# A change to a kernel

A Trainium2 kernel in raw Bass. Each change is traced through the code before it is run; then its result is given, and at the end why.

## The inputs

From the reference program:

~~~python
D_MODEL = 1024
BATCH = 1
SEQ = 256
DEPTH = 1
RET_HEADS = 8
RET_DK = 64
RET_DV = 128
RET_CHUNK = 128
ROPE_BASE = 10000.0
SB_HEADS = 8
SB_DH = 64
SB_BLOCK = 128
PEER_HEADS = 8
N_KEYS = 128
N_EXPERTS = N_KEYS * N_KEYS
PEER_TOPK = 16
PEER_DKEY = 256
PEER_CHUNK = 128
EPS = 1e-6
RET_QK = RET_HEADS * RET_DK
RET_V = RET_HEADS * RET_DV
SB_W = SB_HEADS * SB_DH
IN_SIZES = (RET_QK, RET_QK, RET_V, RET_V, SB_W, SB_W, SB_W, D_MODEL, D_MODEL)
IN_WIDTH = sum(IN_SIZES)
D_MIX = D_MODEL
ATTN_HEADS = 8
ATTN_HD = 64
ATTN_W = ATTN_HEADS * ATTN_HD
MOBA_BLOCK = 256
MOBA_TOPK = 3
Q_BLOCK = 128
REC_HEADS = 4
REC_DK = 128
REC_DV = 128
REC_W = REC_HEADS * REC_DK
REC_VW = REC_HEADS * REC_DV
REC_CHUNK = 64
PEER_NKEYS = 128
PEER_N = PEER_NKEYS * PEER_NKEYS
PEER_TOKEN_BLOCK = 128
NORM_EPS = 1e-6
IN_WIDTHS = [ATTN_W, ATTN_W, ATTN_W, REC_W, REC_W, REC_VW, REC_VW]
IN_COLS = sum(IN_WIDTHS)
IN_SPLITS = [int(c) for c in np.cumsum(IN_WIDTHS)[:-1]]
def setup_inputs(seed=0):
    out = dict(first_inputs(seed))
    for name, value in second_inputs(seed + 1).items():
        if name != "x":
            out[name + "_2"] = value
    return out
def setup_inputs(seed=0):
    import zlib
    import numpy as np
    out = dict(_drawn_inputs(seed))
    spreads = {}
    factors = {'ret_q_norm': 3.087,
     'ret_k_norm': 3.537,
     'ret_group_norm': 3.331,
     'sb_q_norm': 4.626,
     'sb_k_norm': 4.966,
     'rec_norm_g_2': 3.239,
     'norm2_g_2': 5.721}
    for name, (base, spread) in spreads.items():
        noise = np.random.default_rng([zlib.crc32(name.encode()), seed]).standard_normal(out[name].shape)
        drawn = base * np.exp(spread * noise) if base else spread * noise
        out[name] = __import__('jax').numpy.asarray(drawn.astype(out[name].dtype))
    for name, factor in factors.items():
        out[name] = (out[name] * factor).astype(out[name].dtype)
    return out
~~~

## The kernel

This version passes the check below. Parts that the changes do not touch are left out, as marked.

~~~python
from contextlib import ExitStack
import numpy as np
import concourse.bass as bass
from concourse import mybir
P = 128
F32 = mybir.dt.float32
F16 = mybir.dt.float16
F32R = mybir.dt.float32r
U32 = mybir.dt.uint32
ALU = mybir.AluOpType
ACT = mybir.ActivationFunctionType
AX = mybir.AxisListType
D = 1024
S = 256
TT = S // P
KC = D // P
EPS = 1e-6
HEADS = 8
HD = 64
RDV = 128
REC_H = 4
TOPK = 16
NKEY = 128
SLOT = 1024
SC = 256
KH = SLOT // SC
HALVES = KC // KH
RING = 4
# ... lines 29 to 32 left out
def slots_of(groups):
    return [(n, o) for n, _, w in groups for o in range(0, w, SC)]
IN1_SLOTS, IN2_SLOTS = slots_of(IN1), slots_of(IN2)
N_EXP = NKEY * NKEY
E_TILES = N_EXP // P
ROUNDS = E_TILES // RING
Q_TILES = 2 * HEADS
HALF = NKEY // 2
HALF_ROUND = ROUNDS // 2
U_MID = 12
TOK = 8
GROUPS = S // TOK
GATE_SCALE = 2.0 ** 14
assert GROUPS == 2 * HALF_ROUND
POOL_PLACES, DVE_PLACES = (0, 2), (1, 3)
ORDER = [("in1", HALVES * len(IN1_SLOTS)), ("ret", HALVES * 4), ("sb", 4), ("out1", HALVES * 4), ("q1", Q_TILES),
         ("u1", E_TILES), ("v1", E_TILES), ("in2", HALVES * len(IN2_SLOTS)), ("out2", HALVES * 4), ("q2", Q_TILES),
         ("u2", E_TILES), ("v2", E_TILES)]
FIRST, N_SLOTS = {}, 0
# ... lines 52 to 55 left out
HEADNORM = (1, 3, 9, 11)
DVE_SPLITS = range(15, len(IN1_SLOTS))
# ... lines 58 to 110 left out
def block_program(nc, weights, const1, const2, gains, keys_in, x, out):
    with ExitStack() as ctx:
        def sb(name, shape, dt=F32):
            return ctx.enter_context(nc.sbuf_tensor(name, shape, dt))
        def over_at(name, base, at, shape, dt=F32):
            return nc.alloc_sbuf_tensor_at(name, shape, dt, offset=offset_of[base] + at)
        def sem(name):
            return ctx.enter_context(nc.semaphore(name))
        offset_of = {}
        def placed(name, shape, dt=F32):
            offset_of[name] = nc.sbuf_base
            return sb(name, shape, dt)
        ring = sb("ring", [P, RING, SLOT])
        whi = sb("whi", [P, RING, SLOT], F32R)
        wlo = sb("wlo", [P, RING, SLOT], F32R)
        act = placed("act", [P, NKEY, S])
        xres = sb("xres", [P, TT, D])
        hT = placed("hT", [P, KC, S])
        hhi = sb("hhi", [P, KC, S], F32R)
        hlo = over_at("hlo", "hT", 0, [P, KC, S], F32R)
        ident = sb("ident", [P, P])
        iota = sb("iota", [P, NKEY], F16)
        iota16 = sb("iota16", [P, TOPK])
        gcol = sb("gcol", [P, 4, KC])
        val = sb("val", [P, 2, TOPK])
        stat = sb("stat", [P, 8, 16])
        work = placed("work", [P, 5632])
        ps = ctx.enter_context(nc.psum_tensor("ps", [P, 8, 512], F32))
        scores = work[:, 0:2048].rearrange("p (b t c k) -> p b t c k", b=4, t=TT, c=2)
        qT = work[:, 2048:3072].rearrange("p (b c t) -> p b c t", b=2, c=2)
        cand = work[:, 3072:3840].rearrange("p (b k) -> p b k", b=3)
        idx = work[:, 3840:4352].rearrange("p (t h c k) -> p t h c k", t=TT, h=HEADS, c=2).bitcast(U32)
        top = work[:, 4352:4608].rearrange("p (t h k) -> p t h k", t=TT, h=HEADS)
        pos = work[:, 4608:4864].rearrange("p (t h k) -> p t h k", t=TT, h=HEADS).bitcast(U32)
        esel = work[:, 4864:5632].rearrange("p (t w h k) -> p t w h k", t=TT, w=3, h=HEADS)
        small = work[:, 2048:2816]
        idxf = small[:, 0:256].rearrange("p (h c k) -> p h c k", h=HEADS, c=2)
        posab = small[:, 256:512].rearrange("p (c h k) -> p c h k", c=2, h=HEADS).bitcast(U32)
        posf = small[:, 512:768].rearrange("p (c h k) -> p c h k", c=2, h=HEADS)
        half16 = work[:, 2048:4608].bitcast(F16)
        hot2 = half16[:, 0:2048].rearrange("p (b q k) -> p b q k", b=2, q=TOK)
# ... lines 152 to 157 left out
        def carve(at, *shape):
            n = int(np.prod(shape))
            names = "abcd"[:len(shape)]
            ap = flat[:, at:at + n]
            if len(shape) > 1:
                ap = ap.rearrange(f"p ({' '.join(names)}) -> p {' '.join(names)}",
                                  **{c: k for c, k in zip(names[1:], shape[1:])})
            return ap, at + n
        at = 0
        xs, at = carve(at, TT, D)
# ... lines 168 to 189 left out
        def col(n, *shape):
            nonlocal cc
            k = int(np.prod((n,) + shape))
            ap = c1[:, cc:cc + k]
            cc += k
            return ap
# ... lines 196 to 213 left out
        catT, at = carve(at, KC, S)
# ... lines 215 to 240 left out
        def mstat(h, k, t):
            return stat[:, 4, (h % 2) * 6 + 2 * k + t:(h % 2) * 6 + 2 * k + t + 1]
        def mstat2(h, k):
            return stat[:, 4, (h % 2) * 6 + 2 * k:(h % 2) * 6 + 2 * k + 2]
        def level(ap, l):
            h = 1 << (l - 1)
            if len(ap.shape) == 4:
                ap = ap.rearrange("p h t c -> p (h t c)")
            return ap.rearrange("p (n b) -> p n b", b=2 * h), h
# ... lines 250 to 252 left out
        left_ready = sem("left_ready")
# ... lines 254 to 258 left out
        keys2_in = sem("keys2_in")
        x_in = sem("x_in")
        out_done = sem("out_done")
        dve_step = sem("dve_step")
        act_step = sem("act_step")
        nsq = sem("norm_sums_ready")
        nvar = sem("norm_var_ready")
        nstd = sem("norm_std_ready")
        nxs = sem("norm_scaled_ready")
        nT = sem("norm_transposed")
        nout = sem("norm_out_ready")
        nfree = sem("norm_out_act")
        proj_copied = sem("proj_copied")
        hvar = sem("head_var_ready")
        hstd = sem("head_std_ready")
        hready = sem("head_ready")
        hTr = sem("head_transposed")
        hTc = sem("head_transposed_copied")
# ... lines 277 to 294 left out
        t_copied = sem("transposed_copied")
        ya_used = sem("branch_used")
        mix_ready = sem("mixed_ready")
        o_used = sem("out_proj_used")
# ... lines 299 to 321 left out
        peer = []
# ... lines 323 to 333 left out
        def bank(i, a=0, b=512):
            return ps[:, i, a:b]
        def row(w, at):
            return ps[:, 4 + w // 2, bass.ds((w % 2) * S + at, TOK)]
        LEFT = {n: 4 * i for i, n in enumerate(("in1", "ret", "mix", "q1", "in2", "cat", "q2"))}
        @block.sync
        def _(sp):
            def load(k, j):
                sp.dma_start(ring[:, j, :], weights[k * RING + j]).then_inc(slot_in[j], 16)
            for t in range(TT):
                sp.dma_start(xres[:, t, :], x[0, t * P:(t + 1) * P, :]).then_inc(x_in, 16)
            for j in range(RING):
                load(0, j)
            sp.dma_start(c1, const1).then_inc(const_in, 16)
            sp.dma_start(keys1[:, :, :], keys_in[0]).then_inc(const_in, 16)
            sp.dma_start(iota[:, :], gains["iota"]).then_inc(const_in, 16)
            sp.dma_start(iota16[:, :], gains["iota16"]).then_inc(const_in, 16)
            with sp.Fori(1, N_SLOTS // RING) as k:
                for j in range(RING):
                    sp.wait_ge(lo_ready[j], k)
                    load(k, j)
        @block.gpsimd
        def _(pool):
            def lows(first, end, places):
                with pool.Fori(first, end) as k:
                    for j in places:
                        pool.wait_ge(hi_ready[j], k + 1)
                        pool.tensor_tensor(wlo[:, j, :], ring[:, j, :], whi[:, j, :].bitcast(F32), ALU.subtract)\
                            .then_inc(lo_ready[j], 1)
            at = 0
            for b in (1, 2):
                first = FIRST[f"v{b}"] // RING + HALF_ROUND
                lows(at, first, range(RING))
                lows(first, first + HALF_ROUND, POOL_PLACES)
                at = first + HALF_ROUND
            assert at * RING == N_SLOTS or at < N_SLOTS // RING
            if at < N_SLOTS // RING:
                lows(at, N_SLOTS // RING, range(RING))
        N_TURN, N_CONST = 16 * 2, 16 * 4
        def tiles(ap):
            return ap.rearrange("p t (h c) -> p (t h) c", c=HD)
        @block.tensor
        def _(pe):
            def norm_transposes(k):
                pe.wait_ge(nxs, TT * (k + 1))
                for b in range(4):
                    for j in range(2):
                        for t in range(TT):
                            mm = pe.transpose(bank(b, j * S + t * P, j * S + (t + 1) * P),
                                              xs[:, t, (2 * b + j) * P:(2 * b + j + 1) * P], ident[:, :])
                    mm.then_inc(nT, 1)
            def turn16(src, k):
                for b in range(4):
                    for j in range(2):
                        for t in range(TT):
                            mm = pe.transpose(bank(b, j * S + t * P, j * S + (t + 1) * P), src(t, 2 * b + j),
                                              ident[:, :])
                    mm.then_inc(t_ready, 1)
            def split_product(dst, wide, narrow, start, stop):
                pe.matmul(dst, wide[0], narrow[0], start=start, stop=False, skip_group_check=True)
                pe.matmul(dst, wide[0], narrow[1], start=False, stop=False, skip_group_check=True)
                return pe.matmul(dst, wide[1], narrow[0], start=False, stop=stop, skip_group_check=True)
            def natural(lhs, i, u, wait, halves=HALVES, left=None):
                for half in range(halves):
# ... lines 398 to 401 left out
                    for t in range(TT):
                        for c in range(KH):
                            kc = half * KH + c
                            if left is not None and t == 0 and c % 2 == 0:
                                pe.wait_ge(left_ready, left + kc // 2 + 1)
                            mm = split_product(bank(4 + u % 2, t * SC, (t + 1) * SC),
                                               [l[:, kc, t * P:(t + 1) * P] for l in lhs],
# ... lines 409 to 411 left out
            def columns(i, u, wait, left=None):
                for half in range(HALVES):
# ... lines 414 to 417 left out
                    for t in range(2):
                        for c in range(KH):
                            kc = half * KH + c
                            if left is not None and t == 0 and c % 2 == 0:
                                pe.wait_ge(left_ready, left + kc // 2 + 1)
                            mm = split_product(bank(4 + u % 2, t * S, (t + 1) * S),
                                               [w[:, j, c * SC + t * P:c * SC + (t + 1) * P] for w in (whi, wlo)],
                                               (hhi[:, kc, :], hlo[:, kc, :]), kc + t == 0, half == HALVES - 1 and c == KH - 1)
                    mm.then_inc(slot_used, 1)
            H = (hhi, hlo)
            def rows(h):
                return slice(HD * (h % 2), HD * (h % 2) + HD)
# ... lines 430 to 581 left out
            def experts(b, keys):
                n = peer[b]
                first_q, first_u, first_v = FIRST[f"q{b + 1}"], FIRST[f"u{b + 1}"], FIRST[f"v{b + 1}"]
                def tile(j, dst, left=None):
                    for kc in range(KC):
                        if left is not None and kc % 2 == 0:
                            pe.wait_ge(left_ready, left + kc // 2 + 1)
                        c = slice(kc * P, (kc + 1) * P)
                        mm = split_product(dst, (whi[:, j, c], wlo[:, j, c]), (hhi[:, kc, :], hlo[:, kc, :]),
                                           kc == 0, kc == KC - 1)
                    mm.then_inc(slot_used, 1)
# ... lines 593 to 611 left out
                def gates(k, base, c):
                    pe.wait_ge(n["hot_ready"], k * 2 + (base + c + 1))
                    if not (isinstance(k, int) and k * 2 + base + c < 2):
                        pe.wait_ge(n["gates_used"], k * 2 + (base + c - 1))
                    for q in range(TOK):
                        for w in range(2):
                            mm = pe.matmul(bank(6 + c, q * HALF, (q + 1) * HALF), hot2[:, c, q, :],
                                           hot1[:, c, w, q, :], start=(q + w == 0), stop=(w == 1), skip_group_check=True)
                    mm.then_inc(n["gates_ready"], 1)
                def u_round(k, first=False, gated=False):
                    for j in range(RING):
                        pe.wait_ge(lo_ready[j], k + (first_u // RING + 1))
                        if j % 2 == 0 and not first:
                            pe.wait_ge(n["gelu_done"], k * 2 + (j // 2 - 1))
                        tile(j, bank(j // 2, (j % 2) * S, (j % 2 + 1) * S))
                        if gated and j % 2:
                            gates(k, -GROUPS, j // 2)
# ... lines 629 to 643 left out
                pe.wait_ge(n["gelu_done"], E_TILES // 2)
                def v_round(k, first=False, last=False, gated=False):
                    for j in range(RING):
                        pe.wait_ge(lo_ready[j], k + (first_v // RING + 1))
# ... lines 648 to 661 left out
                with pe.Fori(HALF_ROUND, ROUNDS - 1) as k:
                    v_round(k)
                v_round(ROUNDS - 1, last=True)
                pe.wait_ge(slot_used, first_v + E_TILES)
                pe.nop().then_inc(n["acc_ready"], 1)
            pe.wait_ge(turn_in, N_TURN)
            norm_transposes(0)
            pe.wait_ge(const_in, N_CONST)
            attention1()
            norm_transposes(1)
            experts(0, keys1)
            norm_transposes(2)
            attention2()
            norm_transposes(3)
            pe.wait_ge(keys2_in, 16)
            experts(1, keys2)
        @block.scalar
        def _(eng):
            steps = [0]
            def settle(ins):
                steps[0] += 1
                ins.then_inc(act_step, 1)
                eng.wait_ge(act_step, steps[0])
            def norm(k, sem_in, count):
                eng.wait_ge(sem_in, count)
                for t in range(TT):
                    eng.activation(xs[:, t, :], xres[:, t, :], ACT.Square, accum_out=stat[:, 0, t:t + 1])\
                       .then_inc(nsq, 1)
                if k == 0:
                    highs_to(1)
                eng.wait_ge(nvar, k + 1)
                eng.activation(stat[:, 2, 0:TT], stat[:, 1, 0:TT], ACT.Sqrt).then_inc(nstd, 1)
                if k == 0:
                    highs_to(RING)
                for b in (1, 3):
                    eng.wait_ge(nT, 4 * k + b + 1)
                    for j in range(2):
                        c = 2 * b + j
                        eng.activation(hhi[:, c, :], bank(b, j * S, (j + 1) * S), ACT.Copy, scale=gcol[:, k, c:c + 1])
                        eng.activation(hT[:, c, :], bank(b, j * S, (j + 1) * S), ACT.Copy, scale=gcol[:, k, c:c + 1])\
                           .then_inc(nfree, 1)
            split = [0]
            def highs_to(end):
                for m in range(split[0], end):
                    eng.wait_ge(slot_in[m % RING], 16 * (m // RING + 1))
                    if m >= RING:
                        eng.wait_ge(slot_used, m - RING + 1)
                    eng.activation(whi[:, m % RING, :], ring[:, m % RING, :], ACT.Copy).then_inc(hi_ready[m % RING], 1)
                split[0] = end
            def turned(k):
                for b in range(4):
                    eng.wait_ge(t_ready, 4 * k + b + 1)
                    eng.activation(hT[:, 2 * b:2 * b + 2, :], bank(b).rearrange("p (j c) -> p j c", j=2), ACT.Copy)\
                       .then_inc(t_copied, 1)
            def rows(h):
                return slice(HD * (h % 2), HD * (h % 2) + HD)
            FUNC = {"rg": ACT.Silu, "ga": ACT.Sigmoid, "gb": ACT.Sigmoid, "qr": ACT.Silu, "gr": ACT.Silu,
                    "fr": ACT.Sigmoid}
            def attention1():
                for what, i in schedule1():
                    if what == "proj":
                        name, off = IN1_SLOTS[i]
                        eng.wait_ge(slot_used, HALVES * (i + 1))
                        eng.activation(raw1[name][:, :, off:off + SC], bank(4 + i % 2).rearrange("p (t c) -> p t c", t=TT),
                                       FUNC.get(name, ACT.Copy)).then_inc(proj_copied, 1)
                        if i not in DVE_SPLITS:
                            highs_to(HALVES * (i + 1) + RING)
                    elif what == "headnorm":
                        eng.wait_ge(hvar, i + 1)
                        eng.activation(stat[:, 7, :], stat[:, 6, :], ACT.Sqrt).then_inc(hstd, 1)
                    elif what == "headT":
                        name = ("rq", "rk", "sq", "sk")[i]
                        for r in range(2):
                            eng.wait_ge(hTr, 2 * i + r + 1)
                            eng.activation(headsT1[name][:, 2 * r:2 * r + 2, :],
                                           bank((7, 1)[r]).rearrange("p (j c) -> p j c", j=2), ACT.Copy).then_inc(hTc, 1)
                    elif what == "ret_values":
                        eng.wait_ge(rv_ready, i + 1)
                        eng.activation(rety[:, :, i, :], bank(6, 0, S).rearrange("p (t c) -> p t c", t=TT), ACT.Copy)\
                           .then_inc(rv_copied, 1)
                    elif what == "ret_norm" and i == 2:
                        eng.wait_ge(rg_var, 1)
                        eng.activation(stat[:, 4, :], stat[:, 5, :], ACT.Sqrt).then_inc(rg_std, 1)
                    elif what == "sb_scores":
                        eng.wait_ge(neg_ready, i + 1)
                        b = sbt[:, i % 2, :, :]
                        settle(eng.activation(b[:, 3, :], b[:, 2, :], ACT.Exp))
                        eng.activation(b[:, 4, :], b[:, 3, :], ACT.Ln, bias=1.0).then_inc(ln_ready, 1)
                    elif what == "sb_later":
                        eng.wait_ge(arg_ready, i + 1)
                        b = sbt[:, i % 2, :, :]
                        eng.activation(b[:, 3, :], b[:, 2, :], ACT.Exp).then_inc(wexp_ready, 1)
                    elif what == "sb_values":
                        eng.wait_ge(so_ready, i + 1)
                        eng.activation(sbT[rows(i), i // 2, :], ps[rows(i), 2, 0:S], ACT.Copy).then_inc(so_copied, 1)
                turned(0)
                split[0] = FIRST["ret"] + RING
                highs_to(FIRST["out1"] + RING)
                turned(1)
                highs_to(FIRST["q1"] + RING)
            def attention2():
                base = len(IN1_SLOTS)
                eng.wait_ge(g_lbm, 1)
                eng.activation(lbs[:, 4:6, :], lbs[:, 2:4, :], ACT.Exp).then_inc(g_lbe, 1)
                for what, i in schedule2():
                    if what == "proj":
                        name, off = IN2_SLOTS[i]
                        u = base + i
                        eng.wait_ge(slot_used, FIRST["in2"] + HALVES * (i + 1))
                        dst = (colT[name][:, off // P:off // P + 2, :] if name in colT else raw2[name][:, :, off:off + SC])
                        eng.activation(dst, bank(4 + u % 2).rearrange("p (t c) -> p t c", t=2), FUNC.get(name, ACT.Copy))\
                           .then_inc(proj_copied, 1)
                        highs_to(FIRST["in2"] + HALVES * (i + 1) + RING)
                    elif what == "m_scores":
                        eng.wait_ge(m_max, i + 1)
                        for t in range(TT):
                            c = slice(0, P) if t == 0 else slice(P, P + S)
                            eng.activation(ml[:, i % 2, c], ml[:, i % 2, c], ACT.Exp, bias=mstat(i, 0, t),
                                           accum_out=mstat(i, 1, t)).then_inc(m_exp, 1)
                    elif what == "m_turn":
                        eng.wait_ge(m_T, i + 1)
                        if i >= 2:
                            eng.wait_ge(m_out, i - 1)
                        eng.activation(mpT[:, i % 2, :], bank(1, 0, 384), ACT.Copy).then_inc(m_Tc, 1)
                    elif what == "m_values":
                        eng.wait_ge(m_out, i + 1)
                        eng.activation(catT[rows(i), i // 2, :], ps[rows(i), 2, 0:S], ACT.Copy).then_inc(m_outc, 1)
                    elif what == "rec_prep":
                        eng.wait_ge(g_f, 1)
                        eng.activation(dlt.rearrange("p h t c -> p (h t c)"), colT["fr"].rearrange("p h c -> p (h c)"),
                                       ACT.Ln).then_inc(g_log, 1)
                    elif what == "rec_decay" and i:
                        eng.wait_ge(g_dlt, i)
                        if i < 8:
                            v, h = level(dlt, i)
                            eng.activation(v[:, :, h:], v[:, :, h:], ACT.Exp)
                            eng.activation(v[:, :, 0:h], v[:, :, 0:h], ACT.Exp, scale=-1.0).then_inc(g_exp, 1)
                        else:
                            eng.activation(dlt[:, :, 0, :], dlt[:, :, 0, :], ACT.Exp, scale=-1.0)
                            eng.activation(dlt[:, :, 1, :], cum[:, :, 1, :], ACT.Exp).then_inc(g_exp, 1)
                    elif what == "rec_level" and i == 8:
                        eng.wait_ge(g_s, TT * 8 + 1)
                        eng.activation(Sx.rearrange("p h c -> p (h c)"), bank(6), ACT.Copy).then_inc(g_sx, 1)
                    elif what == "rec_values":
                        for t in range(TT):
                            eng.wait_ge(g_y, t + 1)
                            eng.activation(ry[:, t, :, :].rearrange("p h c -> p (h c)"), bank(6 + t), ACT.Copy)\
                               .then_inc(g_yc, 1)
                    elif what == "rec_norm":
                        eng.wait_ge(g_var, 1)
                        eng.activation(stat[:, 7, 0:8], stat[:, 6, 0:8], ACT.Sqrt).then_inc(g_std, 1)
                for b in range(2):
                    eng.wait_ge(t_ready, 8 + b + 1)
                    eng.activation(catT[:, 4 + 2 * b:6 + 2 * b, :], bank(6 + b).rearrange("p (j c) -> p j c", j=2),
                                   ACT.Copy).then_inc(t_copied, 1)
                highs_to(FIRST["q2"] + RING)
            def experts(b):
                n = peer[b]
                first_q, first_u, first_v = FIRST[f"q{b + 1}"], FIRST[f"u{b + 1}"], FIRST[f"v{b + 1}"]
                def high(m, j, k=0):
                    eng.wait_ge(slot_in[j], k * 16 + 16 * (m // RING + 1))
                    eng.wait_ge(slot_used, k * RING + (m - RING + 1))
                    eng.activation(whi[:, j, :], ring[:, j, :], ACT.Copy).then_inc(hi_ready[j], 1)
                for h in range(HEADS + 1):
                    if h < HEADS:
                        eng.wait_ge(slot_used, first_q + 2 * h + 2)
                        if h >= 2:
                            eng.wait_ge(n["s_ready"], h - 1)
                        eng.activation(qT[:, h % 2, :, :], bank(4 + h % 2).rearrange("p (c t) -> p c t", c=2), ACT.Copy)\
                           .then_inc(n["q_copied"], 1)
                        for c in range(2):
                            high(first_q + 2 * h + c + RING, (2 * h + c) % RING)
                    if h:
                        eng.wait_ge(n["s_ready"], h)
                        if h > 4:
                            eng.wait_ge(n["scores_used"], h - 4)
                        eng.activation(scores[:, (h - 1) % 4, :, :, :],
                                       bank(6 + (h - 1) % 2).rearrange("p (t c k) -> p t c k", t=TT, c=2), ACT.Copy)\
                           .then_inc(n["s_copied"], 1)
                def u_round(k):
                    for j in range(0, RING, 2):
                        high(first_u + j + RING, j, k)
                        high(first_u + j + 1 + RING, j + 1, k)
                        eng.activation(act[:, bass.ds(k * RING + j, 2), :], bank(j // 2).rearrange("p (e t) -> p e t", e=2),
                                       gelu).then_inc(n["gelu_done"], 1)
                def left(p, j):
                    eng.activation(shi[:, j, :, :], act[:, bass.ds(p * 2, 2), :], ACT.Copy).then_inc(n["shi_ready"], 1)
                gelu = ACT.Gelu_apprx_tanh if b == 0 else ACT.Gelu
                eng.preload_act_table(gelu)
                with eng.Fori(0, U_MID) as k:
                    u_round(k)
                eng.wait_ge(n["sums_ready"], 1)
                eng.activation(esel[:, :, 2, :, :].rearrange("p t h k -> p t (h k)"),
                               esel[:, :, 2, :, :].rearrange("p t h k -> p t (h k)"), ACT.Exp).then_inc(n["exp_ready"], 1)
                eng.preload_act_table(gelu)
                with eng.Fori(U_MID, ROUNDS) as k:
                    u_round(k)
                eng.wait_ge(n["gates_used"], GROUPS)
                left(0, 0)
                left(1, 1)
                def v_round(k):
                    for j in range(RING):
                        high(first_v + j + RING, j, k)
                        if j % 2:
                            left(k * 2 + (2 + j // 2), j // 2)
                with eng.Fori(0, HALF_ROUND - 1) as k:
                    v_round(k)
                eng.wait_ge(n["gates_used"], 2 * GROUPS)
                with eng.Fori(HALF_ROUND - 1, ROUNDS - 1) as k:
                    v_round(k)
                split[0] = first_v + E_TILES
            eng.dma_start(ident[:, :], gains["ident"]).then_inc(turn_in, 16)
            eng.dma_start(gcol[:, :, :], gains["gcol"]).then_inc(turn_in, 16)
            eng.wait_ge(turn_in, N_TURN)
            norm(0, x_in, 16 * TT)
            attention1()
            norm(1, o_used, 4)
            eng.wait_ge(const_in, N_CONST)
            experts(0)
            highs_to(FIRST["in2"] + RING)
            eng.wait_ge(peer[0]["done"], 4)
            eng.dma_start(c2, const2).then_inc(const2_in, 16)
            eng.dma_start(keys2, keys_in[1]).then_inc(keys2_in, 16)
            norm(2, peer[0]["done"], 4)
            attention2()
            norm(3, o_used, 8)
            experts(1)
            eng.wait_ge(peer[1]["done"], 4)
            eng.dma_start(fgain, gains["fgain"]).then_inc(fgain_in, 16)
            for t in range(TT):
                eng.activation(xs[:, t, :], xres[:, t, :], ACT.Square, accum_out=stat[:, 0, t:t + 1]).then_inc(fin_sq, 1)
            eng.wait_ge(fin_var, 1)
            eng.activation(stat[:, 2, 0:TT], stat[:, 1, 0:TT], ACT.Sqrt).then_inc(fin_std, 1)
            for t in range(TT):
                eng.wait_ge(fin_ready, t + 1)
                eng.dma_start(out[0, t * P:(t + 1) * P, :], xs[:, t, :]).then_inc(out_done, 16)
            eng.wait_ge(out_done, 16 * TT)
        @block.vector
        def _(eng):
            steps = [0]
            def tick(ins):
                steps[0] += 1
                ins.then_inc(dve_step, 1)
            def settle(ins):
                tick(ins)
                eng.wait_ge(dve_step, steps[0])
            def norm(k):
                eng.wait_ge(nsq, TT * (k + 1))
                eng.tensor_scalar(stat[:, 1, 0:TT], stat[:, 0, 0:TT], 1.0 / D, EPS, ALU.mult, ALU.add).then_inc(nvar, 1)
                eng.wait_ge(nstd, k + 1)
                settle(eng.reciprocal(stat[:, 3, 0:TT], stat[:, 2, 0:TT]))
                for t in range(TT):
                    eng.tensor_scalar(xs[:, t, :], xres[:, t, :], stat[:, 3, t:t + 1], None, ALU.mult).then_inc(nxs, 1)
                for b in (0, 2):
                    eng.wait_ge(nT, 4 * k + b + 1)
                    for j in range(2):
                        c = 2 * b + j
                        eng.tensor_scalar(hhi[:, c, :], bank(b, j * S, (j + 1) * S), gcol[:, k, c:c + 1], None, ALU.mult)
                        eng.tensor_scalar(hT[:, c, :], bank(b, j * S, (j + 1) * S), gcol[:, k, c:c + 1], None, ALU.mult)\
                           .then_inc(nout, 1)
                    eng.wait_ge(nout, 4 * k + b + 2)
                    rest(b, hT)
                    eng.wait_ge(nfree, 4 * k + b + 2)
                    rest(b + 1, hT)
            def rest(b, src):
                c = slice(2 * b, 2 * b + 2)
                eng.tensor_tensor(hlo[:, c, :], src[:, c, :], hhi[:, c, :].bitcast(F32), ALU.subtract).then_inc(left_ready, 1)
            def split_left(b, src):
                c = slice(2 * b, 2 * b + 2)
                settle(eng.tensor_copy(hhi[:, c, :], src[:, c, :]))
                rest(b, src)
            def over(ap, n):
                return ap.unsqueeze(2).to_broadcast([P, ap.shape[1], n])
            def attention1():
                split = DVE_SPLITS[0] * HALVES + RING
                for what, i in schedule1():
                    if what == "proj" and i in DVE_SPLITS:
# ... lines 939 to 943 left out
                    elif what == "headnorm":
                        name = ("rq", "rk", "sq", "sk")[i]
                        X = tiles(raw1[name])
                        A, B = tiles(tmpA), tiles(tmpB)
# ... lines 948 to 958 left out
                        if i < 2:
# ... lines 960 to 968 left out
                            last = eng.tensor_tensor(X[:, :, H2:HD], B[:, :, 0:H2], A[:, :, H2:HD], ALU.add)
                        last.then_inc(hready, 1)
                    elif what == "ret_scores":
                        eng.wait_ge(rs_ready, i + 1)
# ... lines 973 to 975 left out
                    elif what == "ret_norm":
                        Y = rety.rearrange("p t h c -> p (t h) c")
                        A = xs.rearrange("p t (h c) -> p (t h) c", c=RDV)
# ... lines 979 to 1017 left out
                        eng.wait_ge(later_ready, i + 1)
                        eng.tensor_tensor(b[:, 2, :], b[:, 1, :], bank(1, 0, 384), ALU.add).then_inc(arg_ready, 1)
                        if i >= 2:
                            eng.wait_ge(so_ready, i - 1)
                        eng.wait_ge(wexp_ready, i + 1)
                        eng.tensor_tensor(b[:, 5, :], b[:, 3, :], strict, ALU.mult).then_inc(w_ready, 1)
                eng.wait_ge(so_copied, HEADS)
                settle(eng.tensor_copy(sbhi[:, :, :], sbT))
                eng.tensor_tensor(sblo[:, :, :], sbT, sbhi[:, :, :].bitcast(F32), ALU.subtract).then_inc(sb_left, 1)
                for b in range(4):
                    eng.wait_ge(t_copied, b + 1)
                    split_left(b, hT)
                eng.wait_ge(proj_copied, len(IN1_SLOTS))
                for u in range(8):
                    c = slice((u % 4) * SC, (u % 4 + 1) * SC)
                    y = bank(4 + u % 2).rearrange("p (t c) -> p t c", t=TT)
                    if u < 4:
                        eng.wait_ge(slot_used, FIRST["ret"] + HALVES * (u + 1))
                        eng.tensor_tensor(mixed[:, :, c], y, raw1["ga"][:, :, c], ALU.mult).then_inc(ya_used, 1)
                    else:
                        eng.wait_ge(slot_used, FIRST["sb"] + u - 4 + 1)
                        eng.tensor_tensor(tmpA[:, :, 0:SC], y, raw1["gb"][:, :, c], ALU.mult).then_inc(ya_used, 1)
                        eng.wait_ge(ya_used, u + 1)
                        last = eng.tensor_tensor(mixed[:, :, c], mixed[:, :, c], tmpA[:, :, 0:SC], ALU.add)
                        if u < 7:
                            settle(last)
                last.then_inc(mix_ready, 1)
                for b in range(4):
                    eng.wait_ge(t_copied, 4 + b + 1)
                    split_left(b, hT)
                residual(0)
            def residual(k):
                for u in range(4):
                    c = slice(u * SC, (u + 1) * SC)
                    eng.wait_ge(slot_used, FIRST[f"out{k + 1}"] + HALVES * (u + 1))
                    eng.tensor_tensor(xres[:, :, c], xres[:, :, c], bank(4 + u % 2).rearrange("p (t c) -> p t c", t=TT),
                                      ALU.add).then_inc(o_used, 1)
            def attention2():
                base = len(IN1_SLOTS)
                eng.wait_ge(const2_in, 16)
                settle(eng.tensor_tensor(lbs[:, 0, :], lbl[:, 0, :], lbl[:, 1, :], ALU.max))
                tick(eng.tensor_tensor(lbs[:, 2, :], lbl[:, 0, :], lbs[:, 0, :], ALU.subtract))
                eng.tensor_tensor(lbs[:, 3, :], lbl[:, 1, :], lbs[:, 0, :], ALU.subtract).then_inc(g_lbm, 1)
                tick(eng.memset(qL, 0.0))
                tick(eng.memset(kL, 0.0))
# ... lines 1063 to 1068 left out
                for what, i in schedule2():
# ... lines 1070 to 1132 left out
                    elif what == "rec_squares":
                        Y = ry.rearrange("p t h c -> p (t h) c")
                        A = rt.rearrange("p t h c -> p (t h) c")
# ... lines 1136 to 1144 left out
                            tick(eng.tensor_tensor(ry[:, t], ry[:, t], rgain, ALU.mult))
                        eng.wait_ge(dve_step, steps[0])
                        eng.wait_ge(proj_copied, base + len(IN2_SLOTS))
                        eng.tensor_tensor(Y, Y, raw2["gr"].rearrange("p t (h c) -> p (t h) c", c=P), ALU.mult)\
                           .then_inc(g_out, 1)
                eng.wait_ge(m_outc, HEADS)
                for b in range(4):
                    if b >= 2:
                        eng.wait_ge(t_copied, 8 + b - 1)
                    split_left(b, catT)
                residual(1)
            def top16(ins, tmp, vals, ids):
                for s, v in zip(ins, vals):
                    tick(eng.max(v[:, 0:8], s))
                eng.wait_ge(dve_step, steps[0])
                for s, w, v, x in zip(ins, tmp, vals, ids):
                    tick(eng.max_index(x[:, 0:8], v[:, 0:8], s))
                    tick(eng.match_replace(w, v[:, 0:8], s, -3.0e38))
                eng.wait_ge(dve_step, steps[0])
                for w, v in zip(tmp, vals):
                    tick(eng.max(v[:, 8:16], w))
                eng.wait_ge(dve_step, steps[0])
                for w, v, x in zip(tmp, vals, ids):
                    tick(eng.max_index(x[:, 8:16], v[:, 8:16], w))
                eng.wait_ge(dve_step, steps[0])
            def experts(b):
                n = peer[b]
                first_v = FIRST[f"v{b + 1}"]
                for h in range(HEADS):
                    eng.wait_ge(n["s_copied"], h + 1)
                    for t in range(TT):
# ... lines 1176 to 1180 left out
                        if t == TT - 1:
                            last.then_inc(n["scores_used"], 1)
                            eng.wait_ge(n["scores_used"], h + 1)
                        else:
# ... lines 1185 to 1223 left out
                def hot(k, c, base, half, j):
                    at = k * (2 * TOK) + c * TOK
                    eng.tensor_tensor(eq1[:, j], iota[:, half * HALF:(half + 1) * HALF].unsqueeze(1).to_broadcast([P, TOK, HALF]),
                                      over(row(0, at), HALF), ALU.is_equal).then_inc(n["eq_ready"], 1)
                    eng.tensor_tensor(hot2[:, j], iota[:, :].unsqueeze(1).to_broadcast([P, TOK, NKEY]), over(row(1, at), NKEY),
                                      ALU.is_equal)
                    eng.wait_ge(n["eq_ready"], k * 2 + (base + c + 1))
                    eng.tensor_tensor(hot1[:, j, 0], eq1[:, j], over(row(2, at), HALF), ALU.mult)
                    eng.tensor_tensor(hot1[:, j, 1], eq1[:, j], over(row(3, at), HALF), ALU.mult).then_inc(n["hot_ready"], 1)
                def apply(k, c, base, half, j):
                    eng.wait_ge(n["gates_ready"], k * 2 + (base + c + 1))
                    a = act[:, half * HALF:(half + 1) * HALF, bass.ds(k * (2 * TOK) + c * TOK, TOK)]
                    eng.tensor_tensor(a, bank(6 + j).rearrange("p (q k) -> p k q", q=TOK), a, ALU.mult)\
                       .then_inc(n["gates_used"], 1)
# ... lines 1238 to 1249 left out
                def rest_of(p, j):
                    eng.wait_ge(n["shi_ready"], p + 1)
                    eng.tensor_tensor(slo[:, j, :, :], act[:, bass.ds(p * 2, 2), :], shi[:, j, :, :].bitcast(F32), ALU.subtract)\
                       .then_inc(n["pair_ready"], 1)
                def low(k, j):
                    eng.wait_ge(hi_ready[j], k + (first_v // RING + 1))
                    eng.tensor_tensor(wlo[:, j, :], ring[:, j, :], whi[:, j, :].bitcast(F32), ALU.subtract)\
                       .then_inc(lo_ready[j], 1)
# ... lines 1258 to 1313 left out
    def decay(key, query):
        d = query - key
        return np.where(d >= 0, np.exp(lg[:, None, None] * np.maximum(d, 0)), 0.0)
# ... lines 1317 to 1323 left out
    def alibi(q, k):
        return np.where(k <= q, -slopes[:, None, None] * (q - k), -1.0e30)
# ... lines 1326 to 1334 left out
def rows_of(v):
    return np.broadcast_to(np.asarray(v).reshape(1, -1), (P, np.asarray(v).size))
def slot_rows(w):
    r, c = w.shape
    return w.reshape(r // P // KH, KH, P, c // SC, SC).transpose(3, 0, 2, 1, 4).reshape(-1, P, SLOT)
def slot_tiles(w):
    return w.reshape(-1, P, KC, P).transpose(0, 3, 2, 1).reshape(-1, P, SLOT)
def kernel(**inputs):
# ... lines 1343 to 1356 left out
    gcol = np.stack([w[k][0].reshape(KC, P) for k in ("norm_attn", "norm_ffn", "norm1_g_2", "norm2_g_2")])
# ... lines 1358 to 1372 left out
    ap = {k: nc.dram_tensor("in_" + k, v.shape, mybir.dt.from_np(v.dtype), kind="ExternalInput").ap() for k, v in arrays.items()}
    out = nc.dram_tensor("out", (1, S, D), F32, kind="ExternalOutput").ap()
# ... lines 1375 to 1378 left out
~~~

## The check

Each version is built for the chip and then run in the instruction-level simulator with its race detector on. The run must end, and the outputs must be finite and agree with the reference within bounds. A version can fail by a data race, a semaphore race, a deadlock, NaN or inf, wrong values, a read of memory that it has not written, or a refusal by the build. The simulator fills memory that was never written with NaN and refuses most reads of bytes that still belong to an earlier tile. The race detector takes semaphore waits and drains, with what follows from them, as order. Queue order serves between TensorE's matmuls and transposes, except in the row-tile case below; on another engine it does not order a compute instruction's write after an earlier compute instruction's read, whatever the distance. It also counts as data races, when nothing orders them, two engines on one PSUM bank and 32-partition quadrant, reads included; two matmuls from different row tiles of one tiling mode into one bank and quadrant; and two Pool instructions in which different Q7 cores both read or both write the same 16 partitions, the cores being counted from each operand's start partition. A wait on an engine's compute instruction covers its earlier compute instructions. Most reads of SBUF or PSUM bytes last written under another tensor's name are refused, padding included.

## Change 1, to the kernel above

~~~diff
--- before.py
+++ after.py
@@ -125,9 +125,8 @@
         wlo = sb("wlo", [P, RING, SLOT], F32R)
         act = placed("act", [P, NKEY, S])
         xres = sb("xres", [P, TT, D])
-        hT = placed("hT", [P, KC, S])
         hhi = sb("hhi", [P, KC, S], F32R)
-        hlo = over_at("hlo", "hT", 0, [P, KC, S], F32R)
+        hlo = sb("hlo", [P, KC, S], F32R)
         ident = sb("ident", [P, P])
         iota = sb("iota", [P, NKEY], F16)
         iota16 = sb("iota16", [P, TOPK])
@@ -142,6 +141,7 @@
         idx = work[:, 3840:4352].rearrange("p (t h c k) -> p t h c k", t=TT, h=HEADS, c=2).bitcast(U32)
         top = work[:, 4352:4608].rearrange("p (t h k) -> p t h k", t=TT, h=HEADS)
         pos = work[:, 4608:4864].rearrange("p (t h k) -> p t h k", t=TT, h=HEADS).bitcast(U32)
+        scale = work[:, 5120:5376].rearrange("p (t c) -> p t c", t=TT)
         esel = work[:, 4864:5632].rearrange("p (t w h k) -> p t w h k", t=TT, w=3, h=HEADS)
         small = work[:, 2048:2816]
         idxf = small[:, 0:256].rearrange("p (h c k) -> p h c k", h=HEADS, c=2)
@@ -262,12 +262,11 @@
         dve_step = sem("dve_step")
         act_step = sem("act_step")
         nsq = sem("norm_sums_ready")
+        n_hi = sem("norm_highs_ready")
         nvar = sem("norm_var_ready")
         nstd = sem("norm_std_ready")
-        nxs = sem("norm_scaled_ready")
-        nT = sem("norm_transposed")
-        nout = sem("norm_out_ready")
-        nfree = sem("norm_out_act")
+        nscale = sem("norm_scale_ready")
+        nT = sem("norm_turned")
         proj_copied = sem("proj_copied")
         hvar = sem("head_var_ready")
         hstd = sem("head_std_ready")
@@ -374,13 +373,14 @@
             return ap.rearrange("p t (h c) -> p (t h) c", c=HD)
         @block.tensor
         def _(pe):
-            def norm_transposes(k):
-                pe.wait_ge(nxs, TT * (k + 1))
+            def norm_turns(k):
+                pe.wait_ge(nscale, TT * (k + 1))
                 for b in range(4):
                     for j in range(2):
                         for t in range(TT):
-                            mm = pe.transpose(bank(b, j * S + t * P, j * S + (t + 1) * P),
-                                              xs[:, t, (2 * b + j) * P:(2 * b + j + 1) * P], ident[:, :])
+                            mm = pe.matmul(bank(b, j * S + t * P, j * S + (t + 1) * P),
+                                           xres[:, t, (2 * b + j) * P:(2 * b + j + 1) * P], scale[:, t, :],
+                                           start=True, stop=True, skip_group_check=True)
                     mm.then_inc(nT, 1)
             def turn16(src, k):
                 for b in range(4):
@@ -665,14 +665,14 @@
                 pe.wait_ge(slot_used, first_v + E_TILES)
                 pe.nop().then_inc(n["acc_ready"], 1)
             pe.wait_ge(turn_in, N_TURN)
-            norm_transposes(0)
+            norm_turns(0)
             pe.wait_ge(const_in, N_CONST)
             attention1()
-            norm_transposes(1)
+            norm_turns(1)
             experts(0, keys1)
-            norm_transposes(2)
+            norm_turns(2)
             attention2()
-            norm_transposes(3)
+            norm_turns(3)
             pe.wait_ge(keys2_in, 16)
             experts(1, keys2)
         @block.scalar
@@ -683,8 +683,9 @@
                 ins.then_inc(act_step, 1)
                 eng.wait_ge(act_step, steps[0])
             def norm(k, sem_in, count):
-                eng.wait_ge(sem_in, count)
+                eng.preload_act_table(ACT.Sqrt)
                 for t in range(TT):
+                    eng.wait_ge(sem_in, count[t])
                     eng.activation(xs[:, t, :], xres[:, t, :], ACT.Square, accum_out=stat[:, 0, t:t + 1])\
                        .then_inc(nsq, 1)
                 if k == 0:
@@ -693,13 +694,12 @@
                 eng.activation(stat[:, 2, 0:TT], stat[:, 1, 0:TT], ACT.Sqrt).then_inc(nstd, 1)
                 if k == 0:
                     highs_to(RING)
-                for b in (1, 3):
+                for b in range(4):
                     eng.wait_ge(nT, 4 * k + b + 1)
                     for j in range(2):
                         c = 2 * b + j
-                        eng.activation(hhi[:, c, :], bank(b, j * S, (j + 1) * S), ACT.Copy, scale=gcol[:, k, c:c + 1])
-                        eng.activation(hT[:, c, :], bank(b, j * S, (j + 1) * S), ACT.Copy, scale=gcol[:, k, c:c + 1])\
-                           .then_inc(nfree, 1)
+                        eng.activation(hhi[:, c, :], bank(b, j * S, (j + 1) * S), ACT.Copy, scale=gcol[:, k, c:c + 1])\
+                           .then_inc(n_hi, 1)
             split = [0]
             def highs_to(end):
                 for m in range(split[0], end):
@@ -711,7 +711,7 @@
             def turned(k):
                 for b in range(4):
                     eng.wait_ge(t_ready, 4 * k + b + 1)
-                    eng.activation(hT[:, 2 * b:2 * b + 2, :], bank(b).rearrange("p (j c) -> p j c", j=2), ACT.Copy)\
+                    eng.activation(hhi[:, 2 * b:2 * b + 2, :], bank(b).rearrange("p (j c) -> p j c", j=2), ACT.Copy)\
                        .then_inc(t_copied, 1)
             def rows(h):
                 return slice(HD * (h % 2), HD * (h % 2) + HD)
@@ -812,7 +812,7 @@
                         eng.activation(stat[:, 7, 0:8], stat[:, 6, 0:8], ACT.Sqrt).then_inc(g_std, 1)
                 for b in range(2):
                     eng.wait_ge(t_ready, 8 + b + 1)
-                    eng.activation(catT[:, 4 + 2 * b:6 + 2 * b, :], bank(6 + b).rearrange("p (j c) -> p j c", j=2),
+                    eng.activation(hhi[:, 4 + 2 * b:6 + 2 * b, :], bank(6 + b).rearrange("p (j c) -> p j c", j=2),
                                    ACT.Copy).then_inc(t_copied, 1)
                 highs_to(FIRST["q2"] + RING)
             def experts(b):
@@ -873,18 +873,18 @@
             eng.dma_start(ident[:, :], gains["ident"]).then_inc(turn_in, 16)
             eng.dma_start(gcol[:, :, :], gains["gcol"]).then_inc(turn_in, 16)
             eng.wait_ge(turn_in, N_TURN)
-            norm(0, x_in, 16 * TT)
+            norm(0, x_in, (16 * TT, 16 * TT))
             attention1()
-            norm(1, o_used, 4)
+            norm(1, o_used, (4, 4))
             eng.wait_ge(const_in, N_CONST)
             experts(0)
             highs_to(FIRST["in2"] + RING)
             eng.wait_ge(peer[0]["done"], 4)
             eng.dma_start(c2, const2).then_inc(const2_in, 16)
             eng.dma_start(keys2, keys_in[1]).then_inc(keys2_in, 16)
-            norm(2, peer[0]["done"], 4)
+            norm(2, peer[0]["done"], (2, 4))
             attention2()
-            norm(3, o_used, 8)
+            norm(3, o_used, (8, 8))
             experts(1)
             eng.wait_ge(peer[1]["done"], 4)
             eng.dma_start(fgain, gains["fgain"]).then_inc(fgain_in, 16)
@@ -911,25 +911,22 @@
                 eng.wait_ge(nstd, k + 1)
                 settle(eng.reciprocal(stat[:, 3, 0:TT], stat[:, 2, 0:TT]))
                 for t in range(TT):
-                    eng.tensor_scalar(xs[:, t, :], xres[:, t, :], stat[:, 3, t:t + 1], None, ALU.mult).then_inc(nxs, 1)
-                for b in (0, 2):
-                    eng.wait_ge(nT, 4 * k + b + 1)
-                    for j in range(2):
-                        c = 2 * b + j
-                        eng.tensor_scalar(hhi[:, c, :], bank(b, j * S, (j + 1) * S), gcol[:, k, c:c + 1], None, ALU.mult)
-                        eng.tensor_scalar(hT[:, c, :], bank(b, j * S, (j + 1) * S), gcol[:, k, c:c + 1], None, ALU.mult)\
-                           .then_inc(nout, 1)
-                    eng.wait_ge(nout, 4 * k + b + 2)
-                    rest(b, hT)
-                    eng.wait_ge(nfree, 4 * k + b + 2)
-                    rest(b + 1, hT)
+                    eng.tensor_scalar(scale[:, t, :], ident[:, :], stat[:, 3, t:t + 1], None, ALU.mult).then_inc(nscale, 1)
+                for c in range(KC):
+                    eng.wait_ge(n_hi, KC * k + c + 1)
+                    last = eng.scalar_tensor_tensor(hlo[:, c, :], bank(c // 2, (c % 2) * S, (c % 2 + 1) * S),
+                                                    gcol[:, k, c:c + 1], hhi[:, c, :].bitcast(F32), ALU.mult, ALU.subtract)
+                    if c % 2:
+                        last.then_inc(left_ready, 1)
             def rest(b, src):
                 c = slice(2 * b, 2 * b + 2)
-                eng.tensor_tensor(hlo[:, c, :], src[:, c, :], hhi[:, c, :].bitcast(F32), ALU.subtract).then_inc(left_ready, 1)
+                eng.tensor_tensor(hlo[:, c, :], src, hhi[:, c, :].bitcast(F32), ALU.subtract).then_inc(left_ready, 1)
+            def turned(i):
+                return bank(i).rearrange("p (j c) -> p j c", j=2)
             def split_left(b, src):
                 c = slice(2 * b, 2 * b + 2)
                 settle(eng.tensor_copy(hhi[:, c, :], src[:, c, :]))
-                rest(b, src)
+                rest(b, src[:, c, :])
             def over(ap, n):
                 return ap.unsqueeze(2).to_broadcast([P, ap.shape[1], n])
             def attention1():
@@ -1021,12 +1018,12 @@
                             eng.wait_ge(so_ready, i - 1)
                         eng.wait_ge(wexp_ready, i + 1)
                         eng.tensor_tensor(b[:, 5, :], b[:, 3, :], strict, ALU.mult).then_inc(w_ready, 1)
+                for b in range(4):
+                    eng.wait_ge(t_copied, b + 1)
+                    rest(b, turned(b))
                 eng.wait_ge(so_copied, HEADS)
                 settle(eng.tensor_copy(sbhi[:, :, :], sbT))
                 eng.tensor_tensor(sblo[:, :, :], sbT, sbhi[:, :, :].bitcast(F32), ALU.subtract).then_inc(sb_left, 1)
-                for b in range(4):
-                    eng.wait_ge(t_copied, b + 1)
-                    split_left(b, hT)
                 eng.wait_ge(proj_copied, len(IN1_SLOTS))
                 for u in range(8):
                     c = slice((u % 4) * SC, (u % 4 + 1) * SC)
@@ -1044,7 +1041,7 @@
                 last.then_inc(mix_ready, 1)
                 for b in range(4):
                     eng.wait_ge(t_copied, 4 + b + 1)
-                    split_left(b, hT)
+                    rest(b, turned(b))
                 residual(0)
             def residual(k):
                 for u in range(4):
@@ -1148,10 +1145,11 @@
                         eng.tensor_tensor(Y, Y, raw2["gr"].rearrange("p t (h c) -> p (t h) c", c=P), ALU.mult)\
                            .then_inc(g_out, 1)
                 eng.wait_ge(m_outc, HEADS)
-                for b in range(4):
-                    if b >= 2:
-                        eng.wait_ge(t_copied, 8 + b - 1)
+                for b in range(2):
                     split_left(b, catT)
+                for b in range(2, 4):
+                    eng.wait_ge(t_copied, 8 + b - 1)
+                    rest(b, turned(4 + b))
                 residual(1)
             def top16(ins, tmp, vals, ids):
                 for s, v in zip(ins, vals):
~~~

### Trace

1. The diff in order.
 - Buffers: `hT` goes; `hlo` gets its own 8 KiB per partition; `scale` is a new view of `work` words 5120:5376, shape [P, 2, 128].
 - Semaphores: `nxs`, `nout`, `nfree` go; `n_hi` and `nscale` come; `nT` is kept under a new label.
 - TensorE: `norm_turns` multiplies `xres` by `scale` into banks 0 to 3, replacing transposes of `xs`.
 - ScalarE `norm`: a Sqrt table preload, per-`t` counts, and `hhi` written for all four banks with `n_hi` per column block.
 - ScalarE `turned` and the end of `attention2`: copies go to `hhi` instead of `hT` and `catT`.
 - VectorE `norm`: writes `scale`, then eight `scalar_tensor_tensor` instructions read banks 0 to 3 into `hlo`.
 - VectorE `rest`: takes an already sliced source; the callers other than `split_left` now pass PSUM banks through `turned(i)`, and one loop moves ahead of the `so_copied` wait.

2. Space. `hT` was 8 × 256 × 4 = 8192 bytes per partition, and `hlo` lay over it. Now `hlo` takes 8192 bytes itself. The net growth is zero, and `scale` adds none. No printed line still names `hT`; lines 152 to 157 and the other left-out lines are not guessed at.

3. `scale` against `esel`. `esel` occupies 4864:5632, with 384 words per `t`, so `scale` covers `t=0, w=2` and `t=1, w=0`. Can one destroy the other while live? In norm 1, TensorE reads `scale`, then increments `nT`; ScalarE waits for it and increments `n_hi`; VectorE waits for that before it reaches `experts`. In norm 2, the `scale` write follows `nsq`, and ScalarE reaches its Square only after `eng.wait_ge(peer[0]["done"], 4)`. Both views carry the name `work`, and `scale` is fully written by the two `tensor_scalar` instructions before TensorE passes `pe.wait_ge(nscale, TT * (k + 1))`. Other tenants of those bytes during attention, if any, are in left-out lines. On the printed lines the two uses are separated.

4. The new matmul. `lhsT` is `xres[:, t, d block]`, [128 tokens, 128 columns]; `rhs` is the identity scaled per token, [128, 128]. The product is `x[token, d] * s[token]` with d on partitions, which is what the transpose of the scaled rows gave. Each output is 128 fp32 columns in one bank. Four matmuls with `start=True` share a bank: does a later one damage an earlier one? The Trainium skill's PSUM page says that `first_mm` clears the bits over the bank, not the data, and none of these four is accumulated onto afterwards. The values stay.

5. Order of `xres` for its new reader. For k=0 ScalarE waits `x_in` at 32, increments `nsq` to 2, VectorE increments `nvar`, ScalarE `nstd`, VectorE `nscale` to 2, and TensorE waits for 2. For k=1 the first link is `o_used` at 4. For k=2 the tuple `(2, 4)` looks weaker than before; is token tile 0 read too early? The line `eng.wait_ge(peer[0]["done"], 4)` stands before `c2` is loaded on the same queue, so the lower count changes nothing. For k=3 the count is 8. The next writer, `residual`, runs on VectorE after all `n_hi` waits, hence after TensorE's reads.

6. Semaphore totals. `nT` gains 4 per norm, and ScalarE waits `4*k + b + 1`: 1, 2, 3, 4, then 5 to 8, up to 16. `n_hi` gains 8 per norm; VectorE waits `8*k + c + 1`: 1 to 8 first, 25 to 32 last. `left_ready` was incremented four times per norm through `rest`; it is now incremented at c = 1, 3, 5, 7, again four. The `LEFT` offsets of 4 per phase still match. No wait is out of reach.

7. Operands of the new VectorE instruction. `in0` is PSUM, the pointer scalar `gcol[:, k, c:c+1]` is SBUF, `in1` is `hhi` in SBUF, and the output is `hlo` in SBUF. Only one tensor input is from PSUM, within the rule. It computes `bank * g - hhi`, the residue that was formerly `hT - hhi`.

8. PSUM banks inside `norm`, run by hand for k=0. The removed code had VectorE read banks 0 and 2 and ScalarE read banks 1 and 3, and the subtraction read `hT` in SBUF. Now both engines read every bank. Is each bank handed over whole? ScalarE, b=0: after `eng.wait_ge(nT, 4 * k + b + 1)` at 1, j=0 reads bank 0 columns 0:256 and does `.then_inc(n_hi, 1)`, giving 1. Then j=1 reads bank 0 columns 256:512 with no wait in front, giving `n_hi` 2 on completion.
 VectorE, c=0: `eng.wait_ge(n_hi, KC * k + c + 1)` asks for 1, and the instruction reads `bank(0, 0, 256)`. The wait covers ScalarE's j=0 only. ScalarE's j=1 read of bank 0 and VectorE's c=0 read of bank 0 are on different engines, on all 128 partitions, and nothing orders them either way.
 Disjoint columns do not help: the same PSUM page records ScalarE-read with VectorE-read on one bank and quadrant as a collision, disjoint columns included. The check counts reads too.

9. The same pattern at a middle trip and the last. c=2 waits for 3, while ScalarE's c=3 reads the same bank 1. c=6 waits for 7, while ScalarE's c=7 reads bank 3. Odd c is safe: c=1 waits for 2, after which ScalarE is on bank 1. No wait of ScalarE concerns VectorE's reads here; its next wait is `nT`, incremented by TensorE, which does not depend on them. So there are four unordered pairs in each norm.

10. The other new PSUM reads. In `turned(k)`, ScalarE reads a whole bank in one activation and increments `t_copied`; VectorE's `rest(b, turned(b))` then reads bank b while ScalarE goes on to b+1. After `attention2` the banks are 6 and 7, one activation each, and VectorE waits 9 and 10. Those hand over whole banks. TensorE's second use of banks 0 to 3 for `mixed` is expected behind `mix_ready`, incremented on VectorE after its reads; the waiting line lies in left-out code.

11. `hhi` overwritten by ScalarE: each write follows `t_ready` or `nT`, and TensorE's increment comes after its earlier reads of `hhi`. `hlo` is written after those waits in turn, except in `split_left`, which follows the `m_outc` wait, so no extra race shows here.

12. Ranking. No deadlock, legality or arithmetic fault appears on the printed lines. The unordered ScalarE and VectorE reads of banks 0 to 3 are certain by the missing order, and they arise in the first norm, before any projection. The forecast is a data race of the PSUM bank kind at norm 0, bank 0.

Verdict before the run: it fails with a data race (chance of passing: 4 in 100).

### Result

The version failed with a data race.

~~~text
PsumBankConflict: PSUM bank conflict (core 0): DVE READ(ps) and the earlier Activation READ(ps) both use PSUM bank 0, partitions 0-31, and nothing orders them: the earlier instruction is Activation instruction #11 and engine DVE is only synchronized with Activation instructions through #10.
Prior Instruction I-6316 : ACT Activation out=[dt.float32r@hhi_set+256:[[2048, 128], [1, 256]]] in=[dt.float32@ps_set+256:[[4096, 128], [1, 256]], 0, dt.float32@gcol_set+1:[[32, 128], [1, 1]], 0] func=ActivationFunctionType.Copy  update:S[norm_highs_ready]++1
Current Instruction I-7604 : DVE TensorScalarPtr wait:S[norm_highs_ready]>=1 out=[dt.float32r@hlo_set:[[2048, 128], [1, 256]]] in=[dt.float32@ps_set:[[4096, 128], [1, 256]], dt.float32@gcol_set:[[32, 128], [1, 1]], dt.float32@hhi_set:[[2048, 128], [1, 256]]] op0=AluOpType.mult reverse0=False op1=AluOpType.subtract reverse1=False apply_transpose=False is_tensor_scalar_addr=False is_scalar_tensor_tensor=True is_tensor_tensor_scan=False negate_second_output=False 
~~~

## Trying a fix

Step 8 found it: the message's Activation read at ps+256 is bank 0's j=1 half, instruction #11, while the VectorE wait `norm_highs_ready>=1` covers only #10. VectorE must wait for both increments of a bank before its first read; step 9's pairs need the same.

~~~diff
--- before.py
+++ after.py
@@ -914,5 +914,5 @@
                     eng.tensor_scalar(scale[:, t, :], ident[:, :], stat[:, 3, t:t + 1], None, ALU.mult).then_inc(nscale, 1)
                 for c in range(KC):
-                    eng.wait_ge(n_hi, KC * k + c + 1)
+                    eng.wait_ge(n_hi, KC * k + (c | 1) + 1)
                     last = eng.scalar_tensor_tensor(hlo[:, c, :], bank(c // 2, (c % 2) * S, (c % 2 + 1) * S),
                                                     gcol[:, k, c:c + 1], hhi[:, c, :].bitcast(F32), ALU.mult, ALU.subtract)
~~~

The waits become 2, 2, 4, 4, 6, 6, 8, 8 plus 8 per norm, so ScalarE has left a bank before VectorE reads it. The last wait is 32, the exact total of `n_hi`, and ScalarE never waits for these VectorE reads, so no cycle arises. No space is added. What remains is a fault hidden behind norm 0, chiefly other tenants of the `scale` words. Chance of passing: 83 in 100.

The patched version passed the check.

The run confirms the one-line patch in the simulator's check. It cures the fault by raising the four even-`c` waits, and gives up only the overlap of VectorE's first-half read with ScalarE's second-half read of the same bank. "ScalarE never waits for these VectorE reads" holds only within one call of `norm`: a later wait such as that of `norm(1, o_used, (4, 4))` is on increments that VectorE makes after the reads of norm 0, without a cycle.

## Why change 1 failed

The deciding rule is that two engines may not access one PSUM bank and 32-partition quadrant at once, reads and disjoint columns included. The Trainium skill's PSUM page measures ScalarE-read with VectorE-read raising `PSUM_COLLISION`, mostly with wrong data. Before the change, `norm` gave VectorE banks 0 and 2 and ScalarE banks 1 and 3. A chip is exposed whenever the reads overlap; no chip run of this kernel is shown.

The trace in hindsight. The forecast was right, and step 8 decided it. Step 9's count of four unordered pairs per norm (c = 0, 2, 4, 6) holds on recount. Step 5 names `residual` as the next writer of `xres`, which fits norms 0 and 2 only; after norms 1 and 3 the code goes on to `experts`, whose handling of `xres` is in left-out lines. The patched version keeps the `scale` view, the `(2, 4)` counts and the reads by `turned(i)`, so the doubts of steps 3, 5 and 10 are settled for the check. Steps 2, 3 and 10 left points to lines not printed.

To carry over. When a change makes two engines access the same PSUM bank and 32-partition quadrant in pieces, check that every access of the one is ordered against every access of the other, reads included, not just against the piece whose result is consumed.
